# A change to a kernel

A Trainium2 kernel in Tile. Each change is traced through the code before it is run; then its result is given, and at the end why.

## The inputs

From the reference program:

~~~python
D_MODEL = 1024
BATCH = 1
SEQ = 512
DEPTH = 1
DEC_BATCH = 1
DEC_SEQ = 32
PAST_LEN = 128
CHUNK = 64
PLE_DIM = 256
M_HEADS = 4
M_INNER = 2 * D_MODEL
M_HD = M_INNER // M_HEADS
CONV_W = 4
H_EXPAND = 128
H_WIDTH = D_MODEL
H_HEADS = H_WIDTH // H_EXPAND
IN_SIZES = (M_INNER, M_INNER, M_INNER, M_HEADS, M_HEADS, H_WIDTH, H_WIDTH, H_WIDTH, H_WIDTH, D_MODEL, D_MODEL)
N_IN = 3 * M_INNER + 2 * M_HEADS + 4 * H_WIDTH + 2 * D_MODEL
EPS = 1e-6
kernel_name = 'mlstm_hgrn2_gated_stream_step'
_drawn_inputs = setup_inputs
def setup_inputs(seed: int = 0) -> dict:
    key = jax.random.key(seed)
    ks = jax.random.split(key, 32)
    nrm = lambda k, s, sc: jax.random.normal(k, s, jnp.float32) * sc
    return {
        'x_prompt': nrm(ks[0], (BATCH, SEQ, D_MODEL), 1.0),
        'x_sample': nrm(ks[1], (DEC_BATCH, DEC_SEQ, D_MODEL), 1.0),
        'state_conv': nrm(ks[2], (DEPTH, DEC_BATCH, CONV_W - 1, M_INNER), 1.0),
        'state_mlstm_C': nrm(ks[3], (DEPTH, DEC_BATCH, M_HEADS, M_HD, M_HD), 0.05),
        'state_mlstm_n': nrm(ks[4], (DEPTH, DEC_BATCH, M_HEADS, M_HD), 0.05),
        'state_mlstm_m': nrm(ks[5], (DEPTH, DEC_BATCH, M_HEADS), 1.0),
        'state_hgrn': nrm(ks[6], (DEPTH, DEC_BATCH, H_HEADS, H_EXPAND, H_EXPAND), 0.1),
        'p_prompt': nrm(ks[7], (DEPTH, BATCH, SEQ, PLE_DIM), 1.0),
        'p_sample': nrm(ks[8], (DEPTH, DEC_BATCH, DEC_SEQ, PLE_DIM), 1.0),
        'norm_g': 1.0 + nrm(ks[9], (DEPTH, D_MODEL), 0.1),
        'w_in': nrm(ks[10], (DEPTH, D_MODEL, N_IN), D_MODEL ** -0.5),
        'b_ig': nrm(ks[11], (DEPTH, M_HEADS), 0.1),
        'b_fg': jnp.linspace(3.0, 6.0, M_HEADS)[None, :] + nrm(ks[12], (DEPTH, M_HEADS), 0.1),
        'conv_w': nrm(ks[13], (DEPTH, CONV_W, M_INNER), CONV_W ** -0.5),
        'conv_b': nrm(ks[14], (DEPTH, M_INNER), 0.02),
        'w_qm': nrm(ks[15], (DEPTH, M_HEADS, M_HD, M_HD), M_HD ** -0.5),
        'w_km': nrm(ks[16], (DEPTH, M_HEADS, M_HD, M_HD), M_HD ** -0.5),
        'mnorm_g': 1.0 + nrm(ks[17], (DEPTH, M_INNER), 0.1),
        'm_skip': 1.0 + nrm(ks[18], (DEPTH, M_INNER), 0.1),
        'w_brm': nrm(ks[19], (DEPTH, M_INNER, D_MODEL), M_INNER ** -0.5),
        'hgrn_lb': nrm(ks[20], (DEPTH + 1, H_WIDTH), 0.1),
        'hnorm_g': 1.0 + nrm(ks[21], (DEPTH, H_WIDTH), 0.1),
        'w_brh': nrm(ks[22], (DEPTH, H_WIDTH, D_MODEL), H_WIDTH ** -0.5),
        'w_out': nrm(ks[23], (DEPTH, D_MODEL, D_MODEL), D_MODEL ** -0.5),
        'w_ple': nrm(ks[24], (DEPTH, PLE_DIM, D_MODEL), PLE_DIM ** -0.5),
        'w_pg': nrm(ks[25], (DEPTH, D_MODEL, D_MODEL), D_MODEL ** -0.5),
        'final_g': 1.0 + nrm(ks[26], (D_MODEL,), 0.1),
    }
def setup_inputs(seed=0):
    import zlib
    import numpy as np
    out = dict(_drawn_inputs(seed))
    spreads = {}
    factors = {'state_hgrn': 8.0, 'm_skip': 3.442}
    for name, (base, spread) in spreads.items():
        noise = np.random.default_rng([zlib.crc32(name.encode()), seed]).standard_normal(out[name].shape)
        drawn = base * np.exp(spread * noise) if base else spread * noise
        out[name] = __import__('jax').numpy.asarray(drawn.astype(out[name].dtype))
    for name, factor in factors.items():
        out[name] = (out[name] * factor).astype(out[name].dtype)
    return out
~~~

## The kernel

This version passes the check below. Parts that the changes do not touch are left out, as marked.

~~~python
from contextlib import ExitStack, nullcontext
import numpy as np
import concourse.bass as bass
import concourse.tile as tile
from concourse import mybir
from concourse._compat import with_exitstack
F32 = mybir.dt.float32
F32R = mybir.dt.float32r
I32 = mybir.dt.int32
U8 = mybir.dt.uint8
AF = mybir.ActivationFunctionType
ALU = mybir.AluOpType
P = 128
D = 1024
KD = D // P
NS = 32
NP = 512
T = NS + NP
# ... lines 19 to 21 left out
KH = HD // P
HH = 8
NB = NP // P
VW = HD + 4
VH = VW // 2
EPS = 1e-6
NEG = -1e30
# ... lines 29 to 38 stand in the diff
NPIECE = 5
AHEAD = 3
SCRATCH = 1024
RAWAHEAD = 4
WQ = 256
BRCONV = 2
EARLY = 8
# ... lines 46 to 52 stand in the diff
V_FG, V_CW, V_CB, V_MG, V_SK, V_LB, V_HG, V_CS, V_GV = 0, 8, 72, 88, 104, 120, 136, 144, 192
NV = 195
@with_exitstack
def hybrid_step(ctx: ExitStack, tc: tile.TileContext, a, o):
    nc = tc.nc
    V, S, G, PE = nc.vector, nc.scalar, nc.gpsimd, nc.tensor
    cp = ctx.enter_context(tc.tile_pool(name="cp", bufs=1))
    wp = ctx.enter_context(tc.tile_pool(name="wp", bufs=NPIECE))
    xp = ctx.enter_context(tc.tile_pool(name="xp", bufs=KD // 2))
    sp = ctx.enter_context(tc.tile_pool(name="sp", bufs=NSLOT))
    tp = ctx.enter_context(tc.tile_pool(name="tp", bufs=2))
    pa = ctx.enter_context(tc.tile_pool(name="pa", bufs=2, space=bass.MemoryType.PSUM))
    dr = ctx.enter_context(tc.tile_pool(name="dr", bufs=1, space=bass.MemoryType.DRAM))
    pd = ctx.enter_context(tc.tile_pool(name="pd", bufs=4, space=bass.MemoryType.PSUM))
    def slot(name, dt=F32):
# ... lines 68 to 73 stand in the diff
        return ap.rearrange("p (a b) -> p a b", a=2)
    def phalves(name):
        return [pd.tile([P, 512], F32, tag="h", name=f"{name}{b}") for b in range(2)]
    def half(b):
        return slice(b * TH, (b + 1) * TH)
    def paux(name):
        return pa.tile([P, 2, 512], F32, tag="a", name=name)
    def split(src, name):
        hi, lo = slot(name + "h", F32R), slot(name + "l", F32R)
        S.copy(hi[:, :T], src)
        V.tensor_tensor(lo[:, :T], src, hi[:, :T].bitcast(F32), ALU.subtract)
        return hi, lo
    def pair_tile(name, ring):
        t = xp.tile([P, 2 * T], F32R, tag=f"x{ring}", name=name)
        return t[:, :T], t[:, T:]
    def psplit(src, name, ring):
        hi, lo = pair_tile(name, ring)
        S.copy(hi, src)
        V.tensor_tensor(lo, src, hi.bitcast(F32), ALU.subtract)
        return hi, lo
    def raw_piece(src, name):
        raw = wp.tile([P, WP], F32, tag="wr", name=name, bufs=NRAW)
        nc.sync.dma_start(raw[:, : src.shape[-1]], src)
        return raw
    made = {}
    def split_piece(raw, name, cols=WP, chunk=WP, eng=V):
        hi = wp.tile([P, WP], F32R, tag="wh", name=name + "h")
        lo = wp.tile([P, WP], F32R, tag="wl", name=name + "l")
        for c in range(0, cols, chunk):
            c = slice(c, min(c + chunk, cols))
# ... lines 104 to 112 left out
    def dense(w, off, step, m, xs, name):
        both = phalves(name)
        n = len(xs)
        for k, (xh, xl) in enumerate(xs):
            for j, (x, xx) in enumerate(((0, xh), (0, xl), (1, xh))):
                for b in range(2):
                    PE.matmul(
                        both[b][:m, :TH],
                        part(w, off + k * step, m, x),
# ... lines 122 to 125 left out
        return [t[:m, :TH] for t in both]
    def rsqrt(y, v, p, n, iters=3):
        t = small("rsq_t", [P, 8], I32)
        u = small("rsq_u", [P, 8])
        V.tensor_scalar(t[:p, :n], v.bitcast(I32), 1, None, ALU.logical_shift_right)
        V.tensor_scalar(y.bitcast(I32), t[:p, :n], -1, 0x5F3759DF, ALU.mult, ALU.add)
        for _ in range(iters):
# ... lines 133 to 135 left out
    vec = cp.tile([P, NV], F32, name="vec")
    def pick(out, op, base, chan, step, keep, fill):
        G.memset(out, keep)
        G.affine_select(
            out=out, in_=out, compare_op=op, fill=fill, base=base, pattern=[[step, P]], channel_multiplier=chan
# ... lines 141 to 148 stand in the diff
    for k in range(KD - 2):
        load(k)
        if k == 3:
            nc.sync.dma_start(vec, a["vec"])
    gv = vec[:MH, V_GV : V_GV + 3]
    ident = cp.tile([P, P], F32, name="ident")
    pick(ident, ALU.not_equal, 0, 1, -1, 0.0, 1.0)
    ones = cp.tile([P, 2], F32, name="ones")
    G.memset(ones, 1.0)
    zero4 = cp.tile([P, 4], F32, name="zero4")
    G.memset(zero4, 0.0)
    one4 = cp.tile([P, 4], F32, name="one4")
    G.memset(one4, 0.0)
    G.memset(one4[:, 0:1], 1.0)
    def vcol(i):
        return vec[:, i : i + 1]
    def rms_cols(acc, blocks, name, pc=None):
        pc = pc or paux(name + "pc")
        n = len(blocks)
        st = small("rms_s", [P, 8])
        V.memset(st[:, :n], 1.0)
        for i, (t0, m) in enumerate(blocks):
            PE.matmul(pc[:m, 0, 2 * i : 2 * i + 2], acc[:, t0 : t0 + m], ones, start=True, stop=True)
# ... lines 172 to 194 left out
    def conv_in(ft, acc, raw):
        ub = conv_tile(ft)
        for b, places in enumerate(conv_parts(ub)):
            for d, c in places:
                if raw:
                    V.tensor_tensor(d, acc[b][:, c], rb[:, b * TH + c.start : b * TH + c.stop], ALU.mult)
                else:
                    S.copy(d, acc[b][:, c])
        return ub
    def conv_scale(ub):
        for d, c in ((slice(3, 35), slice(0, NS)), (slice(38, 550), slice(NS, T))):
# ... lines 206 to 209 left out
    def steps(both, w, ks, off=0, step=P, m=P):
        for k in ks:
            for j, (x, xx) in enumerate(((0, x0[k][0]), (0, x0[k][1]), (1, x0[k][0]))):
                for b in range(2):
                    PE.matmul(
                        both[b][:m, :TH],
                        part(w, off + k * step, m, x),
# ... lines 217 to 220 left out
    uo = cp.tile([P, 16, 2, 3], F32, name="uo")
    ya_d = dr.tile([KD, P, T], F32, name="ya_d")
    ya = []
    st8 = [dict(ub=[], cc=[], cs=[], vt=[], z=[]) for _ in range(MH)]
    cmask = cp.tile([P, P], F32, name="cmask")
    pick(cmask, ALU.is_ge, 0, -1, 1, 0.0, NEG)
    anti = cp.tile([P, P], F32, name="anti")
    pick(anti, ALU.not_equal, 1 - P, 1, 1, 0.0, 1.0)
    cmask3 = cp.tile([3 * NS, NS], F32, name="cmask3")
    vone = cp.tile([3 * NS, 4], F32, name="vone")
    for i in range(3):
# ... lines 232 to 240 stand in the diff
    one, other = half(0), half(1)
    def xf_sums(k):
        ring = f"x{int(k in (1, 2))}"
        h = xp.tile([P, 4, TH], F32R, tag=ring, name=f"xfh{k}")
        l = xp.tile([P, 4, TH], F32R, tag=ring, name=f"xfl{k}")
        u = cp.tile([P, T], F32, tag="lm", name=f"xu{k}")
        x11, x12 = u[:, one], u[:, other]
        x21, x22 = (tp.tile([P, TH], F32, tag="half", name=f"xv{k}{b}", bufs=3) for b in range(2))
        (h1, l1), (h2, l2) = ([t.bitcast(F32) for t in xs[i]] for i in (k, k + KD // 2))
        V.tensor_tensor(u, h1, l1, ALU.add)
        for b, t in enumerate((x21, x22)):
# ... lines 252 to 256 left out
        S.copy(h[:, :2], two(u))
        V.tensor_tensor(l[:, :2], two(u), h[:, :2].bitcast(F32), ALU.subtract)
        S.copy(h[:, 2], x21)
        V.tensor_tensor(l[:, 2], x21, h[:, 2].bitcast(F32), ALU.subtract)
        S.mul(h[:, 3], x22, -1.0)
# ... lines 262 to 264 left out
    class One:
        def __init__(self, key, unit, cut, then):
            self.key, self.unit, self.cut, self.then = key, unit, cut, then
            self.ps = None
        def raws(self):
            return [(self.unit, 0), (self.unit, 1)]
        def blocks(self, times):
            return [
                (
                    times[i],
                    [(self.unit, i // 2)] if i % 2 == 0 else [],
                    self.prepare(i // 2) if i % 2 == 0 else None,
                    self.run(i),
                    [self.key] if i == 3 else [],
                )
                for i in range(4)
            ]
        def prepare(self, i):
            def make(raw):
                if i == 0:
                    self.w = []
                self.w.append(split_piece(raw[self.unit, i], f"wi{self.unit}{i}"))
            return make
        def run(self, i):
            def go():
                if i == 0:
                    self.ps = phalves(f"d{self.unit}")
                halves = (slice(0, self.cut), slice(self.cut, T))
                for k in (2 * i, 2 * i + 1):
                    xh, xl = xs[k]
                    for j, (x, xx) in enumerate(((0, xh), (0, xl), (1, xh))):
                        for b, c in enumerate(halves):
                            PE.matmul(
                                self.ps[b][:, : c.stop - c.start],
                                part(self.w, k * P, P, x),
                                xx[:, c],
                                start=(k == 0 and j == 0),
                                stop=(k == KD - 1 and j == 2),
                            )
                    if k == KD - 1:
                        self.then(self.ps)
                    yield
            return go
# ... lines 308 to 316 stand in the diff
        def blocks(self, times):
            a, b = self.unit, self.other
            k = self.keys
            return [
                (times[0], [(a, 0)], self.make("a11"), self.run("a11", 0, True, self.after1), []),
                (times[1], [(b, 0), (b, 1)], self.make("s2"), self.run("s2", 0, False, self.after6), []),
                (times[2], [(a, 1)], self.make("a12"), self.run("a12", 1, True, self.after2), []),
                (times[3], [], self.make("s3"), self.run("s3", 0, False, self.after7), []),
                (times[4], [], self.make("s1"), self.run("s1", 1, True, self.after5), []),
                (times[5], [], self.make("a22"), self.run("a22", 0, False, self.after4), [k[1]]),
                (times[6], [], self.make("s4"), self.run("s4", 1, False, self.after3), [k[0]]),
            ]
        def make(self, form):
            def go(raw):
                a, b = self.unit, self.other
                q = self.sums
                def add(name, x, y):
                    q[name] = wp.tile([P, WP], F32, tag="wu", name=f"w{name}{a}", bufs=NSUM)
# ... lines 335 to 378 left out
        def put(self, i, b, ps, t, how):
            with tc.high_priority():
                for d, c in self.tiles[i][1][b]:
                    if how == "add":
                        V.tensor_tensor(d, ps[:, c], t[:, c], ALU.add)
                    elif how == "minus":
                        V.scalar_tensor_tensor(d, ps[:, c], -1.0, t[:, c], ALU.mult, ALU.subtract)
                    else:
                        S.mul(d, ps[:, c], -1.0)
# ... lines 388 to 391 left out
        def after7(self, ps):
            self.keep("t167", ps)
            if self.late is not None:
                self.put(1, 1, self.late, self.t["t167"], "minus")
        def after2(self, ps):
            self.put(0, 0, ps, self.t["t1"], "add")
        def after5(self, ps):
            if "t167" in self.t:
                self.put(1, 1, ps, self.t["t167"], "minus")
            else:
                self.late = ps
        def after4(self, ps):
            self.put(1, 0, ps, None, "flip")
            self.thens[1](self.tiles[1][0])
        def after3(self, ps):
            self.put(0, 1, ps, self.t["t16"], "add")
            self.thens[0](self.tiles[0][0])
    def pair(what, f, unit, dest, then):
# ... lines 410 to 429 stand in the diff
            self.order = [b for *_, b in sorted(order, key=lambda x: x[:3])]
            for i, b in enumerate(self.order):
                for key in b[4]:
                    self.when[key] = 2 * (i + 1)
            self.loads = [r for b in self.order for r in b[1]]
            self.raw, self.loaded, self.made = {}, 0, 0
            self.rest = self.steps()
        def prepare(self, upto):
            while self.made < min(upto, len(self.order)):
# ... lines 439 to 444 left out
                if b[2]:
                    with tc.issue_after(self.behind.ins) if self.behind is not None else nullcontext():
                        b[2](self.raw)
                self.made += 1
        def steps(self):
            for i, b in enumerate(self.order):
                self.prepare(i + 1 + AHEAD)
                yield from b[3]()
        def to(self, n):
            while self.done < n:
                next(self.rest, None)
                self.done += 1
        def run(self, chain):
            for n in chain:
                self.to(self.done + n)
# ... lines 460 to 487 left out
    def fill(h):
        def value(f, t):
            st8[h]["vt"][f] = t
# ... lines 491 to 525 left out
        S.activation(fg, fg, AF.Identity, bias=gv[:, 1:2])
# ... lines 527 to 529 left out
        S.activation(e, e, AF.Ln, bias=1.0)
# ... lines 531 to 554 left out
        S.activation(em, em, AF.Exp, scale=-1.0)
# ... lines 556 to 589 left out
    def stage_decay(h):
        bc = tp.tile([P, T + NS], F32, tag="bc", name=f"bc{h}")
        nc.sync.dma_start(bc, nm_d[h : h + 1, :].to_broadcast([P, T + NS]))
        d01 = [slot(f"dm{h}0"), slot(f"dm{h}1")]
        d2 = slot(f"dm{h}2")
# ... lines 595 to 599 left out
        for j in range(NB):
            for i in range(j, NB):
                d = dj[j][:, (i - j) * P : (i - j + 1) * P]
                src = d if i == j else bc[:, NS + i * P : NS + (i + 1) * P]
                S.activation(d, src, AF.Exp, bias=col[:, combo[(j, i)], h : h + 1])
        decayed = S.activation(ds, ds, AF.Exp, bias=cols[:, 0, h : h + 1])
        wi = cp.tile([P, NS], F32, name=f"wi{h}")
        G.tensor_copy(wi, bc[:, T : T + NS])
        st8[h].update(dj=dj, ds=ds, wi=wi, decayed=decayed)
    def triple(src, name, after=None):
        t = small(name, [P, KH, 3, NS], bufs=1)
        for f in range(KH):
            with tc.issue_after(after.ins) if after is not None else nullcontext():
                last = G.tensor_copy(t[:, f], src[f][:, :NS].rearrange("p (o t) -> p o t", o=1).to_broadcast([P, 3, NS]))
        return t.rearrange("p f o t -> p f (o t)"), last
    def stage_k(h):
        cs = st8[h]["cs"]
        kf, ks = [], []
        for u in range(2):
# ... lines 619 to 625 stand in the diff
                    first = read
                kf.append(t)
                kh, kl = slot(f"kh{h}{u}{f}", F32R), slot(f"kl{h}{u}{f}", F32R)
                S.copy(kh[:, :NP], t[:, NS:T])
                V.tensor_tensor(kl[:, :NP], t[:, NS:T], kh[:, :NP].bitcast(F32), ALU.subtract)
                ks.append((kh, kl))
        ksm, copied = triple(kf, "ksm")
        st8[h].update(kf=kf, ks=ks, ksm=ksm, copied=copied)
        return first
    def stage_q(h, u):
        t = st8[h]
        if u == 0:
            t.update(qs=[], qf=small("qf", [P, KH * NS]), qw=small("qw", [P, KH, 2, NS], F32R))
        w = t.pop("wq", None) or weight(a["w_qm"][h, u], f"wq{h}{u}")
# ... lines 640 to 646 stand in the diff
                    read = S.copy(qh[:, half(b)], acc[b])
                    low = V.tensor_tensor(ql[:, half(b)], acc[b], qh[:, half(b)].bitcast(F32), ALU.subtract)
            t["qs"].append((qh, ql))
        if u:
            with tc.issue_after(read.ins):
                S.activation(small("silu", [1, 2]), ident[:1, :2], AF.Silu)
        return low
    def stage_scores(h):
        dj, ds, wi, ks, ksm, qs, qf, qw = (st8[h][k] for k in ("dj", "ds", "wi", "ks", "ksm", "qs", "qf", "qw"))
        for i in range(KH):
            qt = small("qt", [P, NS])
            G.tensor_tensor(qt, qf[:, i * NS : (i + 1) * NS], wi, ALU.mult)
            G.tensor_copy(qw[:, i, 0], qt)
            G.tensor_tensor(qw[:, i, 1], qt, qw[:, i, 0].bitcast(F32), ALU.subtract)
        sh2, sl2 = slot(f"sh2{h}", F32R), slot(f"sl2{h}", F32R)
        st = []
        for j in range(NB):
            pn = paux(f"sc{h}{j}")
            n = NP - j * P
            for f in range(KH):
                for i, (x, y) in enumerate(((0, 0), (0, 1), (1, 0))):
                    PE.matmul(
                        pn[:, 0, :n],
# ... lines 670 to 674 left out
            with tc.high_priority():
                V.tensor_tensor(dj[j], pn[:, 0, :n], dj[j], ALU.mult)
# ... lines 677 to 684 left out
        pn = paux(f"scs{h}")
# ... lines 686 to 699 left out
    def memory(h, f, kw, vv, pool=paux):
        pn = pool(f"C{h}{f}")
        pn = pn if isinstance(pn, list) else [pn[:, 0], pn[:, 1]]
# ... lines 703 to 719 left out
        yield
    kv_d = dr.tile([2 * NB, 2, P, VW], F32, name="kv_d")
    def mchain(h, pump):
        t = st8[h]
        kf, ksm, wi = t["kf"], t["ksm"], t["wi"]
        kw = []
        for b in range(NB):
            yield 4 if h else 1
            pt = paux(f"kt{h}{b}")
            for f in range(KH):
                PE.transpose(pt[:, 0, f * P : (f + 1) * P], kf[f][:, NS + b * P : NS + (b + 1) * P], ident)
            kh, kl = slot(f"kwh{h}{b}", F32R), slot(f"kwl{h}{b}", F32R)
            wc = col[:, 10 + b, h : h + 1]
            with tc.high_priority():
                S.mul(kh[:, :HD], pt[:, 0, :], wc)
                V.scalar_tensor_tensor(kl[:, :HD], pt[:, 0, :], wc, kh[:, :HD].bitcast(F32), ALU.mult, ALU.subtract)
            kw.append((kh, kl))
        yield 4 if h else 1
        pt = paux(f"kts{h}")
        for f in range(KH):
            PE.transpose(pt[: 3 * NS, 0, f * P : (f + 1) * P], ksm[:, f], ident)
        kws = small("kws", [3 * NS, HD], F32R, bufs=1)
        wc = cols[:, 1, h : h + 1]
        with tc.high_priority():
            S.mul(kws, pt[: 3 * NS, 0, :], wc)
            lo = slice(2 * NS, 3 * NS)
            V.scalar_tensor_tensor(kws[lo], pt[lo, 0, :], wc[lo], kws[lo].bitcast(F32), ALU.mult, ALU.subtract)
        c0 = [eslot(f"c0{h}{f}") for f in range(KH)]
# ... lines 748 to 755 stand in the diff
            return ch, cl
        if h:
            yield max(0, max(pump.when["v", f] for f in range(KH)) - pump.done)
        vt = t["vt"]
        vv = []
        for b in range(NB):
            yield 1
            pt = paux(f"vt{h}{b}")
            for f in range(KH):
                PE.transpose(pt[:, 0, f * P : (f + 1) * P], vt[f][:, NS + b * P : NS + (b + 1) * P], ident)
            vh, vl = slot(f"vh{h}{b}", F32R), slot(f"vl{h}{b}", F32R)
            with tc.high_priority():
                S.copy(vh[:, :HD], pt[:, 0, :])
                V.tensor_tensor(vl[:, :HD], pt[:, 0, :], vh[:, :HD].bitcast(F32), ALU.subtract)
            G.tensor_copy(vh[:, HD:VW], one4)
            G.tensor_copy(vl[:, HD:VW], zero4)
            vv.append((vh, vl))
        yield 1
        pt = paux(f"vts{h}")
# ... lines 775 to 777 left out
        vs = small("vs", [3 * NS, VW], F32R, bufs=1)
        with tc.high_priority():
            S.copy(vs[:, :HD], pt[: 3 * NS, 0, :])
        G.tensor_copy(vs[:, HD:VW], vone)
        lo = slice(NS, 2 * NS)
        with tc.high_priority():
            low = V.tensor_tensor(vs[lo, :HD], pt[lo, 0, :], vs[lo, :HD].bitcast(F32), ALU.subtract)
# ... lines 785 to 790 left out
        def new_memory(f, g):
            pn = pd.tile([P, 512], F32, tag="h", name=f"Cs{h}{f}{g}")
# ... lines 793 to 825 left out
        def sample():
            pn = paux(f"nm{h}{NB}")
            for f in range(KH):
                ch, cl = olds[f]
                last = f == KH - 1
# ... lines 831 to 851 left out
        for i in range(NB):
            if i == NB - 1:
                ysm = sample()
            pn = paux(f"nm{h}{i}")
# ... lines 856 to 893 left out
        hs = []
# ... lines 895 to 910 left out
    def stage_br(h):
        hs = st8[h]["hs"]
        for u in range(4):
            w = weight(a["w_brm"][h, u], f"wbm{h}{u}")
            for f in range(2):
                y = eslot(f"y{h}{u}{f}")[:, :T]
                if h:
                    nc.sync.dma_start(y, ya_d[u * 2 + f])
                acc = dense(w, f * P, 256, P, hs, f"ya{h}{u}{f}")
                for b in range(2):
                    if h == 0:
                        S.copy(y[:, half(b)], acc[b])
# ... lines 923 to 929 left out
    lb, lc = cp.tile([P, HH], F32, name="lb"), cp.tile([P, HH], F32, name="lc")
    def hgrn_bounds(decayed):
        l0, l1 = vec[:, V_LB : V_LB + HH], vec[:, V_LB + HH : V_LB + 2 * HH]
        lm, le = small("lbm", [P, HH]), small("lbe", [P, 2, HH])
# ... lines 934 to 938 left out
        def rest():
            V.tensor_tensor(lm, le[:, 0, :], le[:, 1, :], ALU.add)
            V.reciprocal(lm, lm)
            V.tensor_tensor(lb, le[:, 0, :], lm, ALU.mult)
            V.tensor_tensor(lc, le[:, 1, :], lm, ALU.mult)
        return rest
# ... lines 945 to 950 stand in the diff
                sxt.rearrange("p (o t) -> p o t", o=1).to_broadcast([P, 2, P]),
                float(c),
# ... lines 953 to 959 stand in the diff
        V.memset(warm, 0.0)
        wps = paux("warm")
        for _ in range(WARM):
            PE.matmul(wps[:, 0, :P], warm, warm, start=True, stop=True)
        acc = [phalves("u0"), phalves("u1")]
        pc = paux("r0pc")
        u2 = paux("u2")
        acc.append([u2[:, 0], u2[:, 1]])
# ... lines 968 to 970 left out
        for k in range(KD):
            t = xt[k]
            hi, lo = pair_tile(f"x0{k}", k // (KD // 2))
            g = t[:, T : T + 1]
            S.mul(hi, t[:, :T], g)
            V.scalar_tensor_tensor(lo, t[:, :T], g, hi.bitcast(F32), ALU.mult, ALU.subtract)
            x0.append((hi, lo))
            wf[k].append(split_piece(wf[k][0], f"wf{k}", NF * P))
# ... lines 979 to 981 left out
            sqk = slot(f"r0q{k}")[:, :T]
            if k not in (0, 2):
                S.activation(sqk, t[:, :T], AF.Square)
            else:
                G.tensor_tensor(sqk, t[:, :T], t[:, :T], ALU.mult)
            sq.append(sqk)
# ... lines 988 to 1062 left out
        def silu():
            f = len(cc)
            cc.append(conv_silu(f, cv[f]))
            hi, lo = slot(f"cs{f}h", F32R), slot(f"cs{f}l", F32R)
            S.copy(hi[:, :T], cc[f][:, :T])
            cs.append((hi, lo))
        def silu_low(f):
            hi, lo = cs[f]
# ... lines 1071 to 1086 left out
        for _ in range(GATED):
            next(gates)
    with tc.manual_schedule(engines={mybir.EngineType.PE}):
        for h in range(MH):
            if h:
                stage_decay(h)
            else:
                values_out()
                st8[0].update(vt=vt, cc=cc, cs=cs)
                pump = Pump(fill(0))
                pump.to(EARLY)
            stage_k(h)
            if h == 0:
                st8[0]["wq"] = weight(a["w_qm"][0, 0], "wq00")
                with tc.issue_after(made["wq001"][0].ins), tc.issue_after(made["wk011"][1].ins):
                    *_, (nm_d, *rows) = gates
# ... lines 1103 to 1108 left out
            if h == 0:
                pump.behind = low
            else:
                pump = Pump(fill(h))
                pump.to(2)
# ... lines 1114 to 1119 left out
            pump.run(mchain(h, pump))
            pump.end()
            if h < MH - 1:
                last = stage_br(h)
            if h == 0:
                with tc.issue_after(last.ins):
                    lmask = level_masks()
    nc.scalar.dma_start(o["u"], uo)
# ... lines 1128 to 1161 stand in the diff
            )
        def value(h, t):
            hs[h]["ii"] = t
        def gate(h, t):
            S.activation(t[:, :T], t[:, :T], AF.Silu)
            hs[h]["gg"] = t
        def merge_a(f, t):
            S.activation(t[:, :T], t[:, :T], AF.Sigmoid)
            y = slot(f"ya{f}")[:, :T]
            nc.sync.dma_start(y, ya_d[f])
            V.tensor_tensor(y, y, t[:, :T], ALU.mult)
            yas[f] = y
        def merge_b(f, t):
# ... lines 1175 to 1197 stand in the diff
        for li, c in enumerate(LEVELS):
            smp = c < NS
            n = HB if smp else NA
            km = tp.tile([P, NA], F32, tag="vs", name=f"km{h}{c}", bufs=1)
            S.copy(
# ... lines 1203 to 1209 stand in the diff
                    pn[:, 0, b * P : (b + 1) * P],
                    km[:, b * P : (b + 1) * P],
                    view(qq, b * P, ((2 * c, P // (2 * c)), (HB + c, 2), (1, c))),
                    start=True,
                    stop=True,
                )
# ... lines 1216 to 1255 stand in the diff
            G.tensor_tensor(
                aa[:, j],
                at[:, :NA].rearrange("p (b t) -> p b t", b=2),
                tri[:, j : j + 1, :].to_broadcast([P, 2, P]),
# ... lines 1260 to 1265 stand in the diff
        G.memset(kit, 0.0)
# ... lines 1267 to 1280 stand in the diff
            PE.matmul(pu[:, 0, c], kt[:, c], it[:, c], start=True, stop=True)
        PE.matmul(pu[:, 1, :P], kts, its, start=True, stop=True)
        sb = tf
        S.copy(sb[:, :P], pu[:, 0, :P])
        for b, ti in ((1, 0), (2, 2), (3, 3)):
            V.scalar_tensor_tensor(
                sb[:, b * P : (b + 1) * P],
                sb[:, (b - 1) * P : b * P],
                told[:, ti : ti + 1],
                pu[:, 0, b * P : (b + 1) * P],
                ALU.mult,
                ALU.add,
            )
        nc.sync.dma_start(o["Sp"][h], sb[:, (NB - 1) * P : NP])
# ... lines 1295 to 1301 stand in the diff
            PE.matmul(po[:, 0, d], aa[:, j, i, :], it[:, d], start=True, stop=(b == 0))
            if b:
# ... lines 1304 to 1316 stand in the diff
        for b in range(NB):
            S.activation(osq, ov[:, b * P : (b + 1) * P], AF.Square, accum_out=hv[:, b : b + 1])
# ... lines 1319 to 1332 stand in the diff
        for b, (_, _, j) in enumerate(chunks):
            PE.transpose(pt[:, 0, b * P : (b + 1) * P], ov[:, b * P : (b + 1) * P], ident if j else anti)
        PE.transpose(pt[:, 1, :P], osb, anti)
        g = vcol(V_HG + h)
        ob = slot(f"ob{h}")
        V.scalar_tensor_tensor(ob[:, NS:T], pt[:, 0, :], g, gg[:, NS:T], ALU.mult, ALU.mult)
        V.scalar_tensor_tensor(ob[:, :NS], pt[:, 1, P - NS : P], g, gg[:, :NS], ALU.mult, ALU.mult)
        obf.append(ob)
        hs[h].clear()
# ... lines 1342 to 1353 stand in the diff
    for k in range(2):
        t = slot(f"p{k}")
        nc.sync.dma_start(t[:, :T], a["pT"][k])
        ps_.append(split(t[:, :T], f"ps{k}"))
    def ple_units(n):
        for f in range(len(ple), len(ple) + n):
            w = weight(a["w_ple"][f], f"wple{f}", cols=2 * P)
            acc = dense(w, 0, P, P, ps_, f"ple{f}")
            t = eslot(f"pleo{f}")
            for b in range(2):
                S.copy(t[:, half(b)], acc[b])
            ple.append(t)
    obs = [psplit(t[:, :T], f"os{h}", h // (KD // 2)) for h, t in enumerate(obf)]
    ple_units(2)
    ys = xs
    for f in range(KD):
        w = weight(a["w_brh"][f], f"wbh{f}")
        acc = dense(w, 0, P, P, obs, f"yb{f}")
# ... lines 1372 to 1376 left out
        S.copy(yh, t[:, :T])
# ... lines 1378 to 1380 left out
    for f in range(KD):
        t = slot(f"h1{f}")
        nc.sync.dma_start(t[:, :T], a["xT"][f, :, :T])
        w = weight(a["w_out"][f], f"wo{f}")
        acc = dense(w, 0, P, P, ys, f"o{f}")
        for b in range(2):
            V.tensor_tensor(t[:, half(b)], acc[b], t[:, half(b)], ALU.add)
        h1.append(t)
        h1s.append(psplit(t[:, :T], f"h1{f}", f // (KD // 2)))
# ... lines 1390 to 1392 left out
    def pg_unit(b, f):
        c = slice(b * TH, (b + 1) * TH)
# ... lines 1395 to 1425 left out
    with tc.manual_schedule(engines={mybir.EngineType.PE}):
# ... lines 1427 to 1438 left out
        rest = memories()
        for _ in range(TAIL[0]):
            next(rest)
        r = rms_cols(squares[1], blocks, "r11")
        for _ in range(TAIL[1]):
            next(rest)
        norm_out(1, norm_bcast(1, r))
        for _ in rest:
# ... lines 1447 to 1454 left out
def kernel(**inputs):
# ... lines 1456 to 1496 left out
    outs = {
# ... lines 1498 to 1525 left out
~~~

## The check

Each version is built for the chip and then run in the instruction-level simulator with its race detector on. The run must end, and the outputs must be finite and agree with the reference within bounds. A version can fail by a data race, a semaphore race, a deadlock, NaN or inf, wrong values, a read of memory that it has not written, or a refusal by the build. The simulator fills memory that was never written with NaN and refuses most reads of bytes that still belong to an earlier tile. Tile gives a tile its slot at its first write; tiles of one tag take their slots in the order in which the code first writes them, while other ready work may be reordered; a deadlock over slots is found when the kernel is built.

## Change 1, to the kernel above

~~~diff
--- before.py
+++ after.py
@@ -29,10 +29,10 @@
 HB = NP // 2 + NS
 LEVELS = (1, 2, 4, 8, 16, 32, 64)
 GAP = 20
-STEPS = (2, 3, 3, 3, 3, 3, 3)
+STEPS = (4, 4, 4, 4, 4, 4, 4)
 SLOT = 550
 NSLOT = 26
-NEVAC = 12
+NEVAC = 8
 WP = 512
 NRAW = 8
 NSUM = 4
@@ -46,7 +46,7 @@
 WARM = 8
 U3AT = 1
 GATED = 2
-LASTBR = 2
+TAILS = {0: 1, 1: 1, 2: 1, 4: 1}
 WSPLIT = 256
 U5, U7, U4, U6 = range(4)
 TAIL = (5, 4)
@@ -68,6 +68,8 @@
         return sp.tile([P, SLOT], dt, tag="s", name=name)
     def eslot(name, dt=F32):
         return sp.tile([P, SLOT], dt, tag="e", name=name, bufs=NEVAC)
+    def epair(name, dt=F32):
+        return sp.tile([P, 2, SLOT], dt, tag="ee", name=name, bufs=2)
     def small(name, shape, dt=F32, bufs=2, tag=None):
         return tp.tile(shape, dt, tag=tag or name, name=name, bufs=bufs)
     def two(ap):
@@ -141,8 +143,11 @@
         )
     NF = 3
     xt, wf = [], []
+    early = []
     def load(k):
-        t = eslot(f"x{k}")
+        if k % 2 == 0 and k < 4:
+            early.append(epair(f"x{k}"))
+        t = early[k // 2][:, k % 2] if k < 4 else eslot(f"x{k}")
         nc.sync.dma_start(t[:, : T + 1], a["xT"][k])
         xt.append(t)
         wf.append([raw_piece(a["w_first"][k], f"wf{k}r")])
@@ -232,9 +237,10 @@
         G.tensor_copy(cmask3[i * NS : (i + 1) * NS], cmask[:NS, :NS])
         G.tensor_copy(vone[i * NS : (i + 1) * NS], (one4, zero4, one4)[i][:NS])
     tri = cp.tile([P, 2, P], F32, name="tri")
-    pick(tri[:, 0, :], ALU.is_gt, 0, 1, -1, 1.0, 0.0)
+    pick(tri[:, 0, :], ALU.is_ge, 0, 1, -1, 1.0, 0.0)
     pick(tri[:, 1, :], ALU.is_gt, 0, -1, 1, 1.0, 0.0)
     sxt = cp.tile([P, P], F32, name="sxt")
+    dmask = cp.tile([P, HB], U8, name="dmask")
     def masks():
         t = cp.tile([P, T], F32, tag="lm", name="lmask")
         return t[:, :T].bitcast(U8)[:, : len(LEVELS) * HB].rearrange("p (l t) -> p l t", l=len(LEVELS))
@@ -308,9 +314,9 @@
     def plain(t):
         return t, tuple(((t[:, b * TH : (b + 1) * TH], slice(0, TH)),) for b in range(2))
     class Two:
-        def __init__(self, outs, woven=False):
+        def __init__(self, outs, solo=False):
             self.keys, (self.unit, self.other), self.dests, self.thens = zip(*outs)
-            self.sums, self.w, self.t, self.late, self.woven = {}, {}, {}, None, woven
+            self.sums, self.w, self.t, self.late, self.solo = {}, {}, {}, None, solo
         def raws(self):
             a, b = self.unit, self.other
             return [(a, 0), (b, 0), (b, 1), (a, 1)]
@@ -410,20 +416,19 @@
         return Two(
             [((what, f + i), unit + i, lambda f=f + i: dest(f), lambda t, f=f + i: then(f, t)) for i in range(2)]
         )
-    ALONE, HEAD, NEXT, WOVEN, WITHIN = (0, 1, 2, 3), (0, 3, 1, 6, 5, 9, 11), (0, 3, 5, 6, 8, 9, 11), (0, 3, 1, 7, 5, 9, 10), (2, 4, 6, 8)
+    ALONE, HEAD, NEXT = (0, 1, 2, 3), (0, 3, 1, 6, 5, 9, 11), (0, 3, 5, 6, 8, 9, 11)
     class Pump:
         def __init__(self, todo):
             self.done, self.when, self.behind = 0, {}, None
             order, base = [], 0
             for n, e in enumerate(todo):
                 last = todo[n - 1] if n else None
-                woven = isinstance(last, Two) and last.woven
                 if isinstance(e, One):
-                    times, length = (WITHIN, 11) if woven else (ALONE, 4)
-                elif e.woven:
-                    times, length = WOVEN, 0
+                    times, length = ALONE, 4
+                elif e.solo:
+                    times, length = HEAD, 12
                 else:
-                    times, length = NEXT if isinstance(last, Two) else HEAD, 7
+                    times, length = NEXT if isinstance(last, Two) and not last.solo else HEAD, 7
                 for i, b in enumerate(e.blocks(times)):
                     order.append((base + b[0], n, i, b))
                 base += length
@@ -619,7 +624,12 @@
             w = st8[h].pop("wk", None) or weight(a["w_km"][h, u], f"wk{h}{u}", eng=V if h else G)
             for f in range(2):
                 acc = dense(w, f * P, 256, P, cs, f"k{h}{u}{f}")
-                t = eslot(f"kf{h}{u}{f}")
+                if h:
+                    t = eslot(f"kf{h}{u}{f}")
+                else:
+                    if f == 0:
+                        both = epair(f"kf{h}{u}")
+                    t = both[:, f]
                 for b in range(2):
                     read = S.mul(t[:, half(b)], acc[b], HD**-0.5)
                 if u == 0:
@@ -640,7 +650,13 @@
         for f in range(2):
             acc = dense(w, f * P, 256, P, t["cs"], f"q{h}{u}{f}")
             i = u * 2 + f
-            qh, ql = [eslot(f"q{n}{h}{i}", F32R) for n in "hl"] if h else pair_tile(f"q{i}", 1)
+            if h == 0:
+                qh, ql = pair_tile(f"q{i}", 1)
+            elif i < 2:
+                qhl = epair(f"q{h}{i}", F32R)
+                qh, ql = qhl[:, 0], qhl[:, 1]
+            else:
+                qh, ql = [eslot(f"q{n}{h}{i}", F32R) for n in "hl"]
             S.copy(t["qf"][:, i * NS : (i + 1) * NS], acc[0][:, :NS])
             for b in range(2):
                 with tc.high_priority():
@@ -748,8 +764,11 @@
         for f in range(KH):
             nc.sync.dma_start(c0[f][:, :VW], a["C0"][h, f])
         def old(f):
-            new = eslot if f < 2 else slot
-            ch, cl = new(f"c0h{h}{f}", F32R), new(f"c0l{h}{f}", F32R)
+            if f < 2:
+                chl = epair(f"c0p{h}{f}", F32R)
+                ch, cl = chl[:, 0], chl[:, 1]
+            else:
+                ch, cl = slot(f"c0h{h}{f}", F32R), slot(f"c0l{h}{f}", F32R)
             with tc.high_priority():
                 S.copy(ch[:, :VW], c0[f][:, :VW])
                 V.tensor_tensor(cl[:, :VW], c0[f][:, :VW], ch[:, :VW].bitcast(F32), ALU.subtract)
@@ -945,6 +964,16 @@
     def level_masks():
         lmask = masks()
         nc.sync.dma_start(sxt, a["sxt"])
+        G.memset(dmask, 0.0)
+        V.tensor_scalar(
+            dmask[:, : 2 * P].rearrange("p (b t) -> p b t", b=2),
+            sxt.rearrange("p (o t) -> p o t", o=1).to_broadcast([P, 2, P]),
+            0.0,
+            None,
+            ALU.is_equal,
+        )
+        V.tensor_scalar(dmask[:NS, 2 * P :], sxt[:NS, :NS], 0.0, None, ALU.is_equal)
+        G.memset(lmask[:, :, 2 * P :], 0.0)
         for i, c in enumerate(LEVELS):
             V.tensor_scalar(
                 lmask[:, i, : 2 * P].rearrange("p (b t) -> p b t", b=2),
@@ -953,7 +982,7 @@
                 None,
                 ALU.is_ge,
             )
-            V.tensor_scalar(lmask[:, i, 2 * P :], sxt[:, :NS], float(c), None, ALU.is_ge)
+            V.tensor_scalar(lmask[:NS, i, 2 * P :], sxt[:NS, :NS], float(c), None, ALU.is_ge)
         return lmask
     with tc.manual_schedule(engines={mybir.EngineType.Activation, mybir.EngineType.DVE, mybir.EngineType.PE}):
         warm = small("warm", [P, P], bufs=1, tag="vsm")
@@ -1128,34 +1157,29 @@
     NA = NP // 2
     def unrev(t):
         return t[:, HB - 1 :: -1]
-    def view(t, off, dims):
-        base = t[:, 0:T]
+    def view(t, off, dims, n=T):
+        base = t[:, 0:n]
         return bass.AP(base.tensor, base.offset + off, [list(base.ap[0])] + [list(d) for d in dims])
     chunks = ((slice(P, 2 * P), 1, 0), (slice(0, P), 0, 0), (slice(HB, HB + P), 0, 1), (slice(HB + P, T), 1, 1))
     csmp, wide = slice(NA, HB), slice(NA, NA + P)
     hs = [dict() for _ in range(HH)]
     gbs, yas = [None] * KD, [None] * KD
     def units():
-        def forget(h, acc):
+        def forget(h, t):
             lbc, lcc = lb[:, h : h + 1], lc[:, h : h + 1]
-            tf, kk = eslot(f"tf{h}"), eslot(f"hk{h}")
-            S.activation(unrev(tf), acc[0][:, :HB], AF.Sigmoid)
-            S.activation(tf[:, HB:T], acc[1][:, :NA], AF.Sigmoid)
-            S.activation(unrev(kk), acc[0][:, :HB], AF.Sigmoid, scale=-1.0)
-            S.activation(kk[:, HB:T], acc[1][:, :NA], AF.Sigmoid, scale=-1.0)
-            S.activation(tf[:, :T], tf[:, :T], AF.Identity, scale=lcc, bias=lbc)
+            kq = epair(f"hkq{h}")
+            kk = kq[:, 0]
+            S.activation(kk[:, :T], t[:, :T], AF.Sigmoid, scale=-1.0)
             S.mul(kk[:, :T], kk[:, :T], lcc)
-            hs[h].update(tf=tf, kk=kk)
-        def query(h, acc):
-            tf, kk = hs[h]["tf"], hs[h]["kk"]
-            q0, qq, kq = eslot(f"q0{h}"), slot(f"hq{h}"), slot(f"kq{h}")
-            S.activation(unrev(q0), acc[0][:, :HB], AF.Silu)
-            S.activation(q0[:, HB:T], acc[1][:, :NA], AF.Silu)
-            V.tensor_tensor(qq[:, :T], q0[:, :T], tf[:, :T], ALU.mult)
-            V.tensor_tensor(kq[:, :T], q0[:, :T], kk[:, :T], ALU.mult)
-            hs[h].update(q0=q0, qq=qq, kq=kq)
-        def value_tile(h):
-            t = eslot(f"hi{h}")
+            S.activation(t[:, :T], t[:, :T], AF.Sigmoid)
+            S.activation(t[:, :T], t[:, :T], AF.Identity, scale=lcc, bias=lbc)
+            hs[h].update(tf=t, kk=kk, kq=kq)
+        def query(h, t):
+            qq = hs[h]["kq"][:, 1]
+            S.activation(t[:, :T], t[:, :T], AF.Silu)
+            V.tensor_tensor(qq[:, :T], t[:, :T], hs[h]["tf"][:, :T], ALU.mult)
+            hs[h].update(q0=t, qq=qq)
+        def turned(t):
             return t, (
                 ((t[:, HB - 1 : HB - 1 - TH : -1], slice(0, TH)),),
                 ((t[:, HB - 1 - TH :: -1], slice(0, HB - TH)), (t[:, HB:T], slice(HB - TH, TH))),
@@ -1175,23 +1199,29 @@
             S.activation(t[:, :T], t[:, :T], AF.Sigmoid)
             gbs[f] = t
         for h in range(HH):
-            yield One(("f", h), 56 + h, HB, lambda acc, h=h: forget(h, acc))
-            yield One(("q", h), 48 + h, HB, lambda acc, h=h: query(h, acc))
+            yield Two(
+                [
+                    (("q", h), 48 + h, lambda h=h: turned(slot(f"hq{h}")), lambda t, h=h: query(h, t)),
+                    (("f", h), 56 + h, lambda h=h: turned(eslot(f"tf{h}")), lambda t, h=h: forget(h, t)),
+                ],
+                h == 0,
+            )
             yield Two(
                 [
                     (("g", h), 72 + h, lambda h=h: plain(eslot(f"hg{h}")), lambda t, h=h: gate(h, t)),
-                    (("i", h), 64 + h, lambda h=h: value_tile(h), lambda t, h=h: value(h, t)),
-                ],
-                h < HH - 1,
+                    (("i", h), 64 + h, lambda h=h: turned(eslot(f"hi{h}")), lambda t, h=h: value(h, t)),
+                ]
             )
         for f in range(0, KD, 2):
             yield pair("ga", f, 80 + f, lambda f: plain(eslot(f"ga{f}")), merge_a)
             yield pair("gb", f, 88 + f, lambda f: plain(eslot(f"gb{f}")), merge_b)
+    diag = small("diag", [P, 2, P], bufs=1, tag="ksm")
+    G.memset(diag, 0.0)
     def chain(h):
-        tf, kk, q0, qq, kq, ii = (hs[h][k] for k in ("tf", "kk", "q0", "qq", "kq", "ii"))
+        tf, kk, q0, qq, kq = (hs[h][k] for k in ("tf", "kk", "q0", "qq", "kq"))
+        rest = tail(h - 1) if h else None
         at = tp.tile([P, NA + P], F32, tag="bc", name=f"at{h}")
         G.memset(at, 0.0)
-        dg = small("dg", [P, 5])
         told = tf[:, :T]
         ttmp, base = q0, 0
         tsmp = None
@@ -1203,7 +1233,19 @@
                 km.rearrange("p (n j c) -> p n j c", j=2, c=c),
                 view(kk, HB, ((2 * c, NA // (2 * c)), (c - HB, 2), (1, c))),
             )
-            yield STEPS[li]
+            if li == 0:
+                yield 2
+                pn = paux(f"pd{h}")
+                for j in range(2):
+                    for b in range(2):
+                        x = slice(j * HB + b * P, j * HB + (b + 1) * P)
+                        PE.matmul(pn[:, j, b * P : (b + 1) * P], kk[:, x], q0[:, x], start=True, stop=True)
+                PE.matmul(pn[:, 0, NA:HB], kk[:, wide], q0[:, csmp], start=True, stop=True)
+                V.copy_predicated(at[:, :HB], dmask, pn[:, 0, :HB])
+                V.copy_predicated(diag.rearrange("p b t -> p (b t)"), dmask[:, :NA], pn[:, 1, :NA])
+                yield STEPS[li] - 2
+            else:
+                yield STEPS[li]
             pn = paux(f"pl{h}{c}")
             for b in range(2):
                 PE.matmul(
@@ -1216,40 +1258,29 @@
             if smp:
                 PE.matmul(pn[:, 0, NA:HB], kk[:, wide], qq[:, csmp], start=True, stop=True)
             nb, na = n // (2 * c), NA // (2 * c)
-            tb = told[:, : 2 * nb].rearrange("p (n t) -> p n t", t=2)
-            ta = told[:, told.shape[-1] - 2 * na :].rearrange("p (n t) -> p n t", t=2)
             tn = ttmp[:, base : base + nb + na]
-            sides = ((tb, 0, nb, 1, 0), (ta, HB, na, 0, nb))
-            for x, far in ((kk, True), (qq, False)):
-                for t, lo, m, first, _ in sides:
-                    i = first if far else 1 - first
-                    xv = x[:, lo : lo + 2 * c * m].rearrange("p (n t c) -> p n t c", t=2, c=c)
-                    V.tensor_tensor(
-                        xv[:, :, i, :], xv[:, :, i, :], t[:, :, 1 - i : 2 - i].to_broadcast([P, m, c]), ALU.mult
-                    )
-            if told.shape[-1] == 2 * (nb + na):
+            old = told.shape[-1]
+            sides = ((0, nb, 1, 0, 0), (HB, na, 0, old - 2 * na, nb))
+            for lo, m, first, to, _ in sides:
+                x = view(kq.rearrange("p x t -> p (x t)"), lo + first * c, ((SLOT + (c if first == 0 else -c), 2), (2 * c, m), (1, c)))
+                t = view(told, to + 1 - first, ((1 if first else -1, 2), (2, m), (0, c)), old)
+                V.tensor_tensor(x, x, t, ALU.mult)
+            if old == 2 * (nb + na):
                 t = told.rearrange("p (n t) -> p n t", t=2)
                 V.tensor_tensor(tn, t[:, :, 0], t[:, :, 1], ALU.mult)
             else:
-                for t, _, m, _, o_ in sides:
+                for _, m, _, to, o_ in sides:
+                    t = told[:, to : to + 2 * m].rearrange("p (n t) -> p n t", t=2)
                     V.tensor_tensor(tn[:, o_ : o_ + m], t[:, :, 0], t[:, :, 1], ALU.mult)
-            V.copy_predicated(at[:, :NA], lmask[:, li, :NA], pn[:, 0, :NA])
-            if smp:
-                V.copy_predicated(at[:NS, NA:HB], lmask[:NS, li, NA:HB], pn[:NS, 0, NA:HB])
+            V.copy_predicated(at[:, :n], lmask[:, li, :n], pn[:, 0, :n])
             base += nb + na
             if c == NS // 2:
                 tsmp = tn[:, nb - 1 : nb]
             told = tn
-            if li == 0:
-                yield 1
-                pn = paux(f"pd{h}")
-                for b, (c_, _, _) in enumerate(chunks):
-                    PE.matmul(pn[:, 0, 2 * b : 2 * b + 2], kq[:, c_], ones, start=True, stop=True)
-                PE.matmul(pn[:, 0, 2 * NB : 2 * NB + 2], kq[:, wide], ones, start=True, stop=True)
-                V.tensor_copy(dg[:, :NB], pn[:, 0, 0 : 2 * NB : 2])
-                V.tensor_copy(dg[:NS, NB : NB + 1], pn[:NS, 0, 2 * NB : 2 * NB + 1])
-            if li == 2 and h:
-                yield 1
+            if rest is not None and li in TAILS:
+                for _ in range(TAILS[li]):
+                    next(rest)
+            if li == len(LEVELS) - 1 and h:
                 finish(h - 1)
         aa = tp.tile([P, 2, 2, P], F32, tag="kws", name=f"aa{h}", bufs=1)
         for j in range(2):
@@ -1260,6 +1291,10 @@
                 ALU.mult,
             )
         G.tensor_tensor(at[:NS, NA:HB], at[:NS, NA:HB], tri[:NS, 0, :NS], ALU.mult)
+        G.tensor_tensor(aa[:, 1], aa[:, 1], diag, ALU.add)
+        hs[h].update(at=at, aa=aa, told=told, tsmp=tsmp)
+    def tail(h):
+        tf, kk, qq, ii, at, aa, told, tsmp = (hs[h][k] for k in ("tf", "kk", "qq", "ii", "at", "aa", "told", "tsmp"))
         kt, it = kk[:, :NP], ii[:, :NP]
         kit = small("kit", [P, 2, P], tag="qw")
         kts, its = kit[:, 0], kit[:, 1]
@@ -1267,14 +1302,13 @@
         s0 = small("s0", [P, P], tag="qf")
         nc.sync.dma_start(s0, a["S0"][h])
         for n, src, dst, dss in ((0, ii, it, its), (1, kk, kt, kts)):
-            yield n
             pt = paux(f"ht{h}")
             for b, (c, _, _) in enumerate(chunks):
                 PE.transpose(pt[:, 0, b * P : (b + 1) * P], src[:, c], ident)
             PE.transpose(pt[:NS, 1, :P], src[:, csmp], ident)
             S.copy(dst, pt[:, 0, :])
             S.copy(dss[:NS], pt[:NS, 1, :P])
-        yield 3
+            yield 1
         pu = paux(f"su{h}")
         for b in range(NB):
             c = slice(b * P, (b + 1) * P)
@@ -1295,7 +1329,7 @@
         sn = small("sn", [P, P], bufs=1)
         V.scalar_tensor_tensor(sn, s0, tsmp, pu[:, 1, :P], ALU.mult, ALU.add)
         nc.sync.dma_start(o["Ss"][h], sn)
-        yield 2
+        yield 1
         po = paux(f"ho{h}")
         for b, (c, i, j) in enumerate(chunks):
             d = slice(b * P, (b + 1) * P)
@@ -1304,13 +1338,11 @@
                 PE.matmul(po[:, 0, d], qq[:, c], sb[:, (b - 1) * P : b * P], start=False, stop=True)
         PE.matmul(po[:, 1, :P], at[:, wide], its, start=True, stop=False)
         PE.matmul(po[:, 1, :P], qq[:, wide], s0, start=False, stop=True)
-        ov = kq
+        ov = slot(f"ov{h}")
         osb = small("osb", [P, P])
         G.memset(osb, 0.0)
-        for b in range(NB):
-            d = slice(b * P, (b + 1) * P)
-            V.scalar_tensor_tensor(ov[:, d], it[:, d], dg[:, b : b + 1], po[:, 0, d], ALU.mult, ALU.add)
-        V.scalar_tensor_tensor(osb[:NS], its[:NS], dg[:NS, 4:5], po[:NS, 1, :P], ALU.mult, ALU.add)
+        S.copy(ov[:, :NP], po[:, 0, :])
+        S.copy(osb[:NS], po[:NS, 1, :P])
         hv, hr = small("hv", [P, 5]), small("hr", [P, 5])
         V.memset(hv, 1.0)
         osq = small("osq", [P, P], bufs=1, tag="vsm")
@@ -1319,14 +1351,11 @@
         S.activation(osq[:NS], osb[:NS], AF.Square, accum_out=hv[:NS, NB : NB + 1])
         V.tensor_scalar(hv, hv, 1.0 / P, EPS, ALU.mult, ALU.add)
         rsqrt(hr, hv, P, 5)
-        V.tensor_tensor(
-            ov[:, :NP].rearrange("p (b e) -> p b e", b=NB),
-            ov[:, :NP].rearrange("p (b e) -> p b e", b=NB),
-            hr[:, :NB].rearrange("p (b o) -> p b o", o=1).to_broadcast([P, NB, P]),
-            ALU.mult,
-        )
-        V.tensor_scalar(osb[:NS], osb[:NS], hr[:NS, NB : NB + 1], None, ALU.mult)
+        for b in range(NB):
+            S.mul(ov[:, b * P : (b + 1) * P], ov[:, b * P : (b + 1) * P], hr[:, b : b + 1])
+        S.mul(osb[:NS], osb[:NS], hr[:NS, NB : NB + 1])
         hs[h].update(ov=ov, osb=osb)
+        yield 1
     def finish(h):
         ov, osb, gg = (hs[h][k] for k in ("ov", "osb", "gg"))
         pt = paux(f"hoT{h}")
@@ -1342,12 +1371,13 @@
     obf = []
     with tc.manual_schedule(engines={mybir.EngineType.PE}):
         pump = Pump(list(units()))
-        pump.to(8 * LASTBR)
+        pump.to(14)
         stage_br(MH - 1)
         for h in range(HH):
-            pump.to(pump.when["i", h])
+            pump.to(pump.when["q", h])
             pump.run(chain(h))
-        pump.to(pump.done + 16)
+        for i, _ in enumerate(tail(HH - 1)):
+            pump.to(pump.done + (2, 2, 4, 12)[i])
         finish(HH - 1)
         pump.end()
     ps_, ple = [], []
~~~

### Trace

1. The hunks in order.
- Constants: `STEPS` all 4; `NEVAC` 12 to 8, the bufs of tag "e"; `TAILS` replaces `LASTBR`.
- `epair`: tag "ee", `[P, 2, SLOT]`, bufs 2.
- `load`: x0 to x3 go into two pairs.
- `tri[:, 0]` keeps its diagonal; new U8 `dmask`.
- `Two` and `Pump`: `solo` replaces `woven`.
- `kf` of head 0, `q` with i < 2 of later heads, and `old(f)` with f < 2 move to "ee".
- `level_masks`: fills `dmask`, zeroes the sample columns of `lmask`.
- `view` gains `n`; `forget`, `query` and `units` are rewritten around one pair `kq`.
- `diag` takes tag "ksm"; `chain` gets a `pd` product, and its second half becomes `tail`.
- The driver loop uses 14 steps and `pump.when["q", h]`.

2. Space. "e" loses 4 × 2200 bytes; "ee" gains 2 × 4400 bytes. The sum is unchanged. `dmask` adds 288 bytes per partition and `dg` goes away. `diag` is 1024 bytes in tag "ksm", whose older tile is KH·3·32 = 384 floats, 1536 bytes. Small growth, closed.

3. Masks. `G.memset(lmask[:, :, 2 * P :], 0.0)` precedes the writes to `lmask[:NS, i, 2 * P :]`, so rows 32 to 127 are zero. Does `copy_predicated(at[:, :n], lmask[:, li, :n], pn[:, 0, :n])` read unwritten PSUM at n = 288? The two block products write columns 0 to 255 and `kk[:, wide]` has 128 columns, so 256 to 287 are written on all partitions. `dmask` is memset and then written only at `[:NS, 2 * P :]`. Both masks have their writers.

4. The pair access. `kk` sits at offset 0, `qq` at SLOT = 550. Trip c=1, first=1, lo=0: the kk offset is 1; the second step is 550-1, giving 550, the even half of qq. For first=0, lo=288: kk at 288, then qq at 288+551, its odd half. The factor for first=1 starts at `to + 0` and steps +1, so kk takes t[0] and qq t[1], as the removed `1 - i` did. For first=0 it starts at 1 and steps -1. Middle trip c=8: the steps are 542 and 558, the same halves. Last trip c=64: n=256, nb=2, na=2, `old` = 8 from c=32 (nb=4, na=4), so `to` = 4. The last offset in the pair stays below 1100. The indices agree.

5. Is `q0` overwritten before `pd` reads it? `tn = ttmp[:, base ...]` lies in `q0`, but the `pd` matmuls `kk[:, x], q0[:, x]` precede it in code, and both that write and the in-place update of `kk` are later accesses to tracked tiles. The dependence tracking orders them. The diagonal: `at` takes k·q0 where sxt is 0; `tri[:, 0]` keeps it for j=0; for j=1 `tri[:, 1]` drops it and `ALU.add` of `diag` restores it. `diag` was zeroed by `G.memset(diag, 0.0)`. Values hold.

6. Does `query` find `tf`? In `Two.blocks` key 1 ("f") ends in block 5 and key 0 ("q") in block 6; times 9 and 11. `forget` therefore fills `hs[h]["tf"]` first. `tail` yields four times and `TAILS` takes li = 0, 1, 2, 4, so `ov` exists before `finish(h - 1)` at li = 6.

7. Slots of "ee" in the HGRN part. `hkq{h+1}` needs the slot of `hkq{h-1}`, last read by `po` of `tail(h - 1)` at li = 4 of chain h. PE needs `hkq{h+1}` only in chain h+1, later in PE order. No cycle there.

8. Slots of "e" in chain h. Held: tf, hi, hg of h-1, the same three of h, and tf of h+1: seven of eight. `hg` of h+1 starts around the end of the chain, after `tail(h - 1)` has released tf and hi. This fits. For h ≥ 1 in the mLSTM part: kf 4 + q (i = 2, 3) 4 = 8; c0 takes 4 after the `kf` transposes are issued. When `old` gets "ee" from the q pairs depends on left-out lines; not judged.

9. Slots of "e" at the end. `pair("gb", f, ...)` has `plain(eslot(f"gb{f}"))`, and `merge_b` ends with `gbs[f] = t`. Eight tiles gb0 to gb7 stay recorded. The ga tiles fit beside them: gb0 to gb5 plus ga6, ga7 is 8; `merge_a` multiplies ga into a `slot` tile and frees it, so gb6 and gb7 enter. After `pump.end()` all eight "e" slots hold gb tiles.

10. Who asks for "e" next? `ple_units(2)` runs before `for f in range(KD): w = weight(a["w_brh"][f], ...)`. It has `t = eslot(f"pleo{f}")` and `S.copy(t[:, half(b)], acc[b])`. pleo0 is a ninth tile. Before the change 8 + 2 = 10 fitted in 12; now the limit is 8. Could a gb tile be freed earlier? The printed uses are the in-place sigmoid and `gbs[f] = t`; the consumer is in left-out lines 1372 to 1376, inside the `yb` loop, where the gate meets `acc`. Nothing printed reads gb before that loop.

11. Can the `yb` loop overtake the ple copies? This section is outside `manual_schedule`, so other ready work may be reordered. But `dense` takes `phalves`, two tiles of tag "h", with `bufs=4` in `pd`. ple0 takes two and ple1 takes two. First writes of a tag follow code order, so `yb0` needs a bank of ple0. That bank is freed by `S.copy` into pleo0, which waits for an "e" slot, which waits for gb0, which is read only with yb0's `acc`. The cycle is closed: pleo0, gb0, yb0, ple0's PSUM, pleo0. `psplit` in between uses tags x0/x1 and frees no "e" slot.

12. Weighing. The masks, the pair view and the split of `chain` and `tail` hold as far as printed. The fault is the count of tag "e": eight gb tiles plus pleo0 in eight slots, with all four "h" banks behind it. It does not depend on timing, and the build would meet it before any simulation. What remains unseen is the exact gb consumer. The forecast is a slot deadlock at build.

Verdict before the run: it deadlocks (chance of passing: 8 in 100).

### Result

The version deadlocked.

~~~text
DeadlockException: Deadlock detected!
Tile yb00_13903 (needed by I-13905, InstMatmult from kernel.py::121) is waiting for a slot of tag 'h' of pool 'pd' (bufs=4); all of that tag's slots are held by ple00_13851, ple01_13852, ple10_13874, ple11_13875.
Tile pleo0_13865 (needed by I-13866, InstTensorCopy from kernel.py::1394) is waiting for a slot of tag 'e' of pool 'sp' (bufs=8); all of that tag's slots are held by gb0_12589, gb1_12590, gb2_13044, gb3_13045, gb4_13347, gb5_13348, gb6_13635, gb7_13636.
Tile wbh21h_14033 (needed by I-14035, InstTensorCopy from kernel.py::106) is waiting for a slot of tag 'wh' of pool 'wp' (bufs=5); all of that tag's slots are held by wbh00h_13895, wbh01h_13899, wbh10h_13962, wbh11h_13966, wbh20h_14029.
Tile wbh6r512_14295 (needed by I-14296, InstDMACopy from kernel.py::98) is waiting for a slot of tag 'wr' of pool 'wp' (bufs=8); all of that tag's slots are held by wbh2r512_14027, wbh3r0_14092, wbh3r512_14094, wbh4r0_14159, wbh4r512_14161, wbh5r0_14226, wbh5r512_14228, wbh6r0_14293.
If the tiles on a line above must be live at the same time, raise bufs= for their tag or give some of them another tag.
  line 1539, in kernel: with tile.TileContext(nc) as tc:
~~~

## Trying a fix

Steps 9 to 11 found it: pleo0 meets gb0 to gb7 in the eight "e" slots, and yb00 waits for the four "h" slots that ple00 to ple11 hold. The four lost "e" slots became two "ee" pairs, idle by then; pleo0 to pleo3 fit them.

~~~diff
--- before.py
+++ after.py
@@ -1381,5 +1381,5 @@
         finish(HH - 1)
         pump.end()
-    ps_, ple = [], []
+    ps_, ple, plep = [], [], []
     for k in range(2):
         t = slot(f"p{k}")
@@ -1390,5 +1390,7 @@
             w = weight(a["w_ple"][f], f"wple{f}", cols=2 * P)
             acc = dense(w, 0, P, P, ps_, f"ple{f}")
-            t = eslot(f"pleo{f}")
+            if f < 4 and f % 2 == 0:
+                plep.append(epair(f"pleo{f}"))
+            t = plep[f // 2][:, f % 2] if f < 4 else eslot(f"pleo{f}")
             for b in range(2):
                 S.copy(t[:, half(b)], acc[b])
~~~

The "ee" slots are free after tail(HH - 1), so pleo0 and pleo1 are written without a gb slot, and the "h" tiles drain into yb0. Four pleo tiles stay off "e", which restores the old total of twelve places, and no space is added. The risks are left-out readers of ple that need a whole tile, unseen late uses of "e", and a wrong value in the rewritten chain that the deadlock hid. Chance of passing: 76 in 100.

The patched version passed the check.

The run confirms the cure in the simulator, though the patched version was not run on a chip. The patch gives pleo0 to pleo3 places in tag "ee", leaves any later pleo tile on "e", and keeps `NEVAC = 8`. It gives up little: pleo0 and pleo1, like pleo2 and pleo3, now release their space as one tile. `NEVAC = 10`, untested, would be about 4400 bytes per partition dearer, more than the pools leave free. That the left-out readers of `ple` accept a slice of a pair was a guess, borne out by the pass.

## Why change 1 failed

A tile waits until a slot of its tag is free, and the engine instruction that first writes it waits with it, so that instruction's PSUM source stays occupied. The rule comes from the bufs in the code and the settled order of first writes within a tag. Before the change twelve slots protected the untouched `eslot` line in `ple_units`: eight gb tiles and two pleo tiles make ten.

On a chip. The build stops while the instructions are being ordered, so no program exists and nothing reaches a chip.

The trace in hindsight. The forecast of a slot deadlock at build was right, and steps 9 to 11 decided it. In step 11, "`yb0` needs a bank of ple0" holds. One sentence of step 3 is false: after its memset `dmask` is written not only at `[:NS, 2 * P :]` but also at `dmask[:, : 2 * P]`; this does not bear on the deadlock. The gb consumer in step 10 rested on left-out lines, as it said. The "ee" doubt left in step 8 is settled by the patched version, which keeps those lines and passed the check.

To carry over. When the bufs of a tag are cut, count the tiles held across every later phase that uses that tag, including code the diff leaves untouched, and see whether a blocked tile's producer holds PSUM that the holders' reader needs.
